# A change to a kernel

A Trainium2 kernel in Tile. Each change is traced through the code before it is run; then its result is given, and at the end why.

## The inputs

From the reference program:

~~~python
D_MODEL = 1024
BATCH = 1
SEQ = 512
DEPTH = 2
DEC_BATCH = 8
DEC_SEQ = 8
PAST_LEN = 4096
PAGE_SIZE = 128
N_MIXERS = 2
N_A = (DEPTH + 1) // 2
N_B = DEPTH // 2
A_WIDTH = 2 * D_MODEL
A_CONV = 3
B_WIDTH = 2 * D_MODEL
B_CONV = 4
B_HEADS = 4
B_DK = B_WIDTH // B_HEADS
B_DV = B_WIDTH // B_HEADS
B_CHUNK = 64
RMS_EPS = 1e-6
LN_EPS = 1e-5
kernel_name = "hybrid_shortconv_mlstm_step"
_drawn_inputs = setup_inputs
def setup_inputs(seed: int = 0) -> dict:
    key = jax.random.key(seed)
    ks = jax.random.split(key, 24)
    f32 = jnp.float32
    def nrm(k, shape, scale):
        return jax.random.normal(k, shape, f32) * scale
    ig_bias = nrm(ks[19], (N_B, B_HEADS), 0.1)
    fg_bias = jnp.linspace(3.0, 6.0, B_HEADS, dtype=f32)[None, :] + nrm(ks[20], (N_B, B_HEADS), 0.01)
    return {
        'x_prompt': nrm(ks[0], (BATCH, SEQ, D_MODEL), 1.0),
        'x_sample': nrm(ks[1], (DEC_BATCH, DEC_SEQ, D_MODEL), 1.0),
        'state_conv_a': nrm(ks[2], (N_A, DEC_BATCH, A_CONV - 1, A_WIDTH), 1.0),
        'state_conv_b': nrm(ks[3], (N_B, DEC_BATCH, B_CONV - 1, B_WIDTH), 1.0),
        'state_C': nrm(ks[4], (N_B, DEC_BATCH, B_HEADS, B_DK, B_DV), B_DK ** -0.5),
        'state_n': nrm(ks[5], (N_B, DEC_BATCH, B_HEADS, B_DK), B_DK ** -0.5),
        'state_m': nrm(ks[6], (N_B, DEC_BATCH, B_HEADS), 1.0),
        'norm_w': 1.0 + nrm(ks[7], (DEPTH, D_MODEL), 0.02),
        'final_norm_w': 1.0 + nrm(ks[8], (D_MODEL,), 0.02),
        'a_w_in': nrm(ks[9], (N_A, D_MODEL, 4 * A_WIDTH), D_MODEL ** -0.5),
        'a_conv_w': nrm(ks[10], (N_A, A_CONV, A_WIDTH), A_CONV ** -0.5),
        'a_w_out': nrm(ks[11], (N_A, A_WIDTH, D_MODEL), A_WIDTH ** -0.5),
        'b_w_in': nrm(ks[12], (N_B, D_MODEL, 2 * B_WIDTH), D_MODEL ** -0.5),
        'b_conv_w': nrm(ks[13], (N_B, B_CONV, B_WIDTH), B_CONV ** -0.5),
        'b_conv_b': nrm(ks[14], (N_B, B_WIDTH), 0.02),
        'b_w_q': nrm(ks[15], (N_B, B_WIDTH, B_HEADS * B_DK), B_WIDTH ** -0.5),
        'b_w_k': nrm(ks[16], (N_B, B_WIDTH, B_HEADS * B_DK), B_WIDTH ** -0.5),
        'b_w_v': nrm(ks[17], (N_B, B_WIDTH, B_HEADS * B_DV), B_WIDTH ** -0.5),
        'b_w_if': nrm(ks[18], (N_B, 3 * B_WIDTH, 2 * B_HEADS), (3 * B_WIDTH) ** -0.5),
        'b_b_if': jnp.concatenate([ig_bias, fg_bias], axis=-1),
        'b_skip': 1.0 + nrm(ks[21], (N_B, B_WIDTH), 0.02),
        'b_onorm_w': 1.0 + nrm(ks[22], (N_B, B_WIDTH), 0.02),
        'b_w_out': nrm(ks[23], (N_B, B_WIDTH, D_MODEL), B_WIDTH ** -0.5),
    }
def setup_inputs(seed=0):
    import zlib
    import numpy as np
    out = dict(_drawn_inputs(seed))
    spreads = {}
    factors = {}
    for name, (base, spread) in spreads.items():
        noise = np.random.default_rng([zlib.crc32(name.encode()), seed]).standard_normal(out[name].shape)
        drawn = base * np.exp(spread * noise) if base else spread * noise
        out[name] = __import__('jax').numpy.asarray(drawn.astype(out[name].dtype))
    for name, factor in factors.items():
        out[name] = (out[name] * factor).astype(out[name].dtype)
    return out
~~~

## The kernel

This version passes the check below. Parts that the changes do not touch are left out, as marked.

~~~python
from collections import deque
from contextlib import ExitStack, nullcontext
import numpy as np
import concourse.bass as bass
from concourse import mybir
F32 = mybir.dt.float32
F32R = mybir.dt.float32r
BF16 = mybir.dt.bfloat16
AF = mybir.ActivationFunctionType
ALU = mybir.AluOpType
PSUM = bass.MemoryType.PSUM
DRAM = bass.MemoryType.DRAM
P = 128
# ... lines 14 to 16 left out
NW = W // P
NH = 4
NP = 512
NS = 64
NT = NP + NS
BIG = 2.0 ** 100
KSCALE = 512.0 ** -0.5
HALVES = ((0, 256, 256), (256, 576, 512))
COLS = {}
_n = 0
for _name, _cnt in (("norm0", 8), ("norm1", 8), ("fin", 8), ("ca0", 16), ("ca1", 16), ("ca2", 16),
                    ("cb0", 16), ("cb1", 16), ("cb2", 16), ("cb3", 16), ("cbias", 16), ("skip", 16),
                    ("onorm", 16), ("eps", 1)):
    COLS[_name] = _n
    _n += _cnt
NCOL = _n
CST = {}
_n = 0
for _name, _cnt in (("ident", 128), ("ones", 128), ("causal", 128), ("smask", 256), ("sel", 64),
                    ("seln", 4), ("gmask", 4), ("k_low", 1), ("v_low", 1), ("v_one", 2)):
    CST[_name] = (_n, _cnt)
    _n += _cnt
NCST = _n
N_SLOT = 70
HT = NT // 2
PACE = 3.45
NSQ = 4
H0 = 4
H1 = 2
# ... lines 46 to 54 stand in the diff
WARM = 28
KEEP = 3
def trunk(tc, io):
    nc = tc.nc
    ctx = ExitStack()
    with ctx:
        act = ctx.enter_context(tc.tile_pool(name="act", bufs=N_SLOT))
        wpool = ctx.enter_context(tc.tile_pool(name="wpool", bufs=2))
        const = ctx.enter_context(tc.tile_pool(name="const", bufs=1))
        small = ctx.enter_context(tc.tile_pool(name="small", bufs=2))
        accs = [None, None]
        bank_tag = ["blk"]
        def accumulators(name, blocks=None):
            for i in (1,) if blocks is None else (1, 0):
                if accs[i] is not None:
                    accs[i][0].close()
                    accs[i] = None
            for i in (0, 1) if blocks else (1,):
                stack = ctx.enter_context(ExitStack())
                accs[i] = stack, stack.enter_context(tc.tile_pool(name=f"{name}{i}", bufs=4, space=PSUM))
        loads = {}
        def load_buffers(tag, name, bufs=None):
            for t in ("C", "raw") if tag == "raw" else ("C",):
                if t in loads:
                    loads.pop(t)[0].close()
            stack = ctx.enter_context(ExitStack())
            loads[tag] = stack, stack.enter_context(tc.tile_pool(name=name, bufs=1)), bufs
        def load_tile(name, tag):
            uid[0] += 1
            return loads[tag][1].tile([P, 2, 512], F32, name=f"{name}{uid[0]}", tag=tag, bufs=loads[tag][2])
        dram = ctx.enter_context(tc.tile_pool(name="dram", bufs=1, space=DRAM))
        uid = [0]
        layer0 = [False]
        def X(n=NT, name="x"):
            uid[0] += 1
            if layer0[0]:
                return loads["C"][1].tile([P, n], F32, name=f"{name}{uid[0]}", tag="X", bufs=7)
            if name == "pu":
                return T(n, name=name)
            return loads["C"][1].tile([P, n], F32, name=f"{name}{uid[0]}", tag=name, bufs=3 if name == "ws" else 1)
        def T(n=NT, dt=F32, name="t"):
            uid[0] += 1
            SLOTS[f"{name}{uid[0]}"] = n
# ... lines 98 to 106 stand in the diff
        def bank(name="b"):
            uid[0] += 1
            return accs[bank_tag[0] == "b1"][1].tile([P, 512], F32, name=f"{name}{uid[0]}", tag=bank_tag[0], bufs=4)
        def S(shape, dt=F32, name="s", bufs=2):
            uid[0] += 1
            return small.tile(shape, dt, name=f"{name}{uid[0]}", tag=name, bufs=bufs)
        def flat(acc, n=NT):
            return acc[:, 256:256 + n]
        load = nc.sync.dma_start
        store = nc.sync.dma_start
        store_act = nc.scalar.dma_start
        add_load = nc.gpsimd.dma_start
        cols = const.tile([P, NCOL], F32, name="cols")
        cst = const.tile([P, NCST], F32, name="cst")
# ... lines 121 to 123 left out
        def c(name, a=0, b=None):
            o, n = CST[name]
            return cst[:, o + a:o + (n if b is None else b)]
        last_hi, last_act = [], [None]
        def split(src, scale=None, n=NT):
            hi, lo = R(n, "hi"), R(n, "lo")
            if scale is None:
                nc.scalar.copy(hi, src)
                nc.vector.tensor_tensor(lo, src, hi.bitcast(F32), ALU.subtract)
            else:
                last_hi[:] = [nc.scalar.activation(hi, src, AF.Copy, scale=scale).ins]
                nc.vector.scalar_tensor_tensor(lo, src, scale, hi.bitcast(F32), ALU.mult, ALU.subtract)
# ... lines 136 to 140 left out
        work = deque()
        def run(n=1):
            for _ in range(min(n, len(work))):
                work.popleft()()
# ... lines 145 to 150 left out
        def tick(us):
            if clock[1] is not None:
                clock[0] += us
                while stream and clock[0] >= clock[1]:
                    clock[0] -= clock[1]
                    stream.popleft()[1]()
                    if len(stream) == 64 - NEARLY:
                        clock[1] = PACE
        def weight_tile():
            return load_tile("wr", "raw").rearrange("p a (k x) -> p (a k) x", x=P)
        def split_weights(raw, i, keep=False):
            if keep:
                hi, lo = [R(512, n).rearrange("p (k x) -> p k x", x=P) for n in ("kh", "kl")]
            else:
                uid[0] += 1
                hi = wpool.tile([P, 4, P], F32R, name=f"wh{uid[0]}", tag="hi", bufs=4)
                lo = wpool.tile([P, 4, P], F32R, name=f"wl{uid[0]}", tag="lo", bufs=4)
# ... lines 168 to 174 left out
        def weights(chunk, keep=False, raw=None):
            if raw is None:
                raw = raw_weights(chunk)
            return [split_weights(raw, i, keep) for i in range(2)]
        def step(acc, w, xs, k, first, last, parts=HALVES):
            hi, lo = w[k // 4]
            xh, xl = xs[k]
            for p, (a, x) in enumerate(((hi, xh), (hi, xl), (lo, xh))):
                for i, j, o in parts:
                    nc.tensor.matmul(acc[:, o:o + j - i], a[:, k % 4, :], x[:, i:j], start=(first and k == 0 and p == 0),
                                     stop=(last and k == 7 and p == 2))
        def products(acc, w, xs, first, last, pops=(), parts=HALVES, hook=None):
            fence = nullcontext
            for k in range(8):
                if hook and hook[0] == k:
                    ins = hook[1]()
                    fence = lambda: tc.issue_after(ins)
                with fence():
                    step(acc, w, xs, k, first, last, parts)
                if k in pops:
                    run()
                tick(0.735 if len(parts) == 2 else 0.36)
        def gemm(chunk0, nchunk, xs, pops=()):
            acc = mm("acc")
            for c_ in range(nchunk):
                products(acc, weights(chunk0 + c_), xs[8 * c_:8 * c_ + 8], c_ == 0, c_ == nchunk - 1, pops)
            return acc
        def parts_of(src):
            uid[0] += 1
            n = src.shape[1]
            hi, lo = [wpool.tile([P, n, P], F32R, name=f"w{t[0]}{uid[0]}", tag=t if n == 4 else t[0] + "x",
                                 bufs=4 if n == 4 else 2) for t in ("hi", "lo")]
# ... lines 207 to 216 left out
        def blocks_of(a, b, b11, xb):
            (ah, al), (bh, bl), (xh, xl) = a, b, xb
            f, g = slice(0, HT), slice(HT, NT)
            return {"t1": (ah[:, f], al[:, f]), "t2": (ah[:, g], al[:, g]), "t3": (bh[:, f], bl[:, f]),
                    "t4": (bh[:, g], bl[:, g]), "b11": b11, "b21": (xh[:, f], xl[:, f]), "b22": (xh[:, g], xl[:, g])}
        def forms(xa, xb):
            a, b = mixed(xa, xb)
            o = R(name="hl")
# ... lines 225 to 228 left out
        def block_sums(r1, r2, n):
            a11, a12, a21, a22 = [r[:, i:n:2, :] for r in (r1, r2) for i in range(2)]
            s1, s2 = ([X(512, name="ws").rearrange("p (k x) -> p k x", x=P) for _ in range(2)] if n == 8 else
# ... lines 232 to 235 left out
        def block_weights(c1, c2, six=False):
            if layer0[0]:
# ... lines 238 to 241 left out
                s1, s2 = [X(512, name="ws").rearrange("p (k x) -> p k x", x=P) for _ in range(2)]
# ... lines 243 to 255 left out
        def block_pair(c1, c2, fs, xs, out1, out2, add, mid=None, then=None, pops=0, groups=None,
                       behind=()):
            if groups is None:
                groups, behind = ahead_of.pop((c1, c2))
# ... lines 260 to 265 left out
            def product(bank_, block_, form, start):
                ws = [parts_of(g[block_]) for g in groups]
                for n, (w, g) in enumerate(zip(ws, fs)):
                    for j, forms_ in enumerate(g):
                        hi, lo = forms_[form]
                        for i, (a, x) in enumerate(((w[0], hi), (w[0], lo), (w[1], hi))):
# ... lines 272 to 281 left out
            nc.scalar.activation(by, bx, AF.Copy, scale=-1.0)
            run(pops)
# ... lines 284 to 287 left out
            run(pops)
# ... lines 289 to 294 left out
            run(pops)
            if pops:
# ... lines 297 to 304 left out
            run(pops)
            product(by, a22, "t4", False)
            run(pops)
# ... lines 308 to 334 left out
            if pops:
# ... lines 336 to 343 left out
        def mark(w, x):
            for b in [block("mark") for _ in range(4)]:
                nc.tensor.matmul(b, w, x, start=True, stop=True)
        def plain(ba, bb, chunk, xs, start, w=()):
            w = w or weights(chunk)
            n = 4 * len(w)
            for k in range(n):
                (hi, lo), (xh, xl) = w[k // 4], xs[k]
                for i, (a, x) in enumerate(((hi, xh), (hi, xl), (lo, xh))):
# ... lines 353 to 355 left out
                if k % 2:
                    run()
                    if n == 8:
                        drip()
        def gemm_pair(c1, c2, fs, xs, out1, out2, mid=None, then=None, pops=0):
            if (c1, c2) not in ahead_of:
                block_weights(c1, c2)
            block_pair(c1, c2, fs, xs, out1, out2, False, mid, then, pops)
        def gemm_first(c1, c2, fs, xs, out1, out2, mid, then):
# ... lines 365 to 370 left out
            work.extend([lambda: None, *mid])
            block_pair(c1, c2, fs[0:4], None, out1, out2, True, then=then, pops=1)
# ... lines 373 to 380 left out
        def rms_columns(ssq, b, fast=False):
            n = ssq[0].shape[1] // b
            sums = bank("sums")[0:b, 0:n]
            for j, t in enumerate(ssq):
# ... lines 385 to 389 left out
            r = S([P, 4], name="rs")[0:b, 0:n]
            if fast:
                nc.scalar.activation(r, sums, AF.Abs_reciprocal_sqrt, bias=col("eps")[0:b, :], scale=1.0 / D)
# ... lines 393 to 399 left out
        def rms_spread(r):
            b, n = r.shape
            diag = T(b * n, name="diag")[0:b, :].rearrange("p (i t) -> p i t", t=b)
            acc = bank("rms")[:, 0:b * n]
# ... lines 404 to 408 left out
        def conv_steps(cv, u, ext, taps):
# ... lines 410 to 412 left out
            def first():
                nc.scalar.activation(cv, u, AF.Copy, scale=taps[h])
# ... lines 415 to 428 left out
        def warm_up(n):
            b = bank("warm")
            for _ in range(n):
# ... lines 432 to 440 left out
        raw01 = [weight_tile() for _ in range(2)]
# ... lines 442 to 449 left out
        acc01 = [mm("acc") for _ in range(2)]
        for k in range(KD):
# ... lines 452 to 456 left out
            for c_ in range(2):
                step(acc01[c_], w01[c_], h1, k, True, True)
# ... lines 459 to 461 left out
        w2 = weights(2)
# ... lines 463 to 466 left out
        def raw_product(acc, w=None):
            if w is not None:
                products(acc, w, h1, True, True)
# ... lines 470 to 478 left out
        with tc.issue_after(raw_product(acc01[1])):
            w3 = weights(3)
            for k in range(NSQ, KD):
                sumsq(ssq, xs[k], False)
        raw_product(mm("acc"), w2)
        rc = [rms_columns([ssq[:, 288 * i:288 * i + 288]], 96) for i in range(2)]
        first_blocks(0)
        raw_product(mm("acc"), w3)
# ... lines 487 to 496 left out
        for f in range(NW):
# ... lines 498 to 508 left out
            work.append(gated)
            work.extend(conv_steps(cv, u, ext_f, [col("ca0", f), col("ca1", f), col("ca2", f)]))
            work.append(saved)
# ... lines 512 to 515 left out
            if f + 1 < NW:
                cx = [T(name="cx") if f < 11 else X(name="cx") for _ in range(2)]
            if f == 0:
                for i in range(2):
                    acc = mm("acc")
                    products(acc, weights(4 + i), h1, True, True)
# ... lines 522 to 526 left out
            elif f + 1 < NW:
                block_pair(4 * f + 4, 4 * f + 5, fs, None, *cx, False, pops=1)
            run(len(work))
            if 0 < f < NW - 2:
                block_weights(4 * f + 8, 4 * f + 9)
            def product(i):
                if f == 0:
                    return raws[i]
                acc = mm("acc")
                products(acc, weights(4 * f + i, raw=zb[i - 2]), h1, True, True)
# ... lines 537 to 556 left out
        h2 = []
        for m in range(KD):
            acc = gemm(64 + 2 * m, 2, ya)
# ... lines 560 to 563 left out
            h2.append(split(x, col("norm1", m)))
# ... lines 565 to 569 left out
        for f in range(2):
            acc = gemm(80 + f, 1, h2)
# ... lines 572 to 578 left out
        for f in range(NW):
# ... lines 580 to 586 left out
            else:
                acc = gemm(80 + f, 1, h2)
# ... lines 589 to 613 left out
            if f >= LAG:
                for _ in range(5):
# ... lines 616 to 619 left out
        def gates(group, tiles):
            w = S([P, P], name="wif")
            later_load(out=w, in_=io["wif"][group])
            for a, b, _ in HALVES:
                g = bank("g")
# ... lines 625 to 637 left out
        def by_token(t, dup, scale, prompt, sample):
            pa, pb = bank("ta"), bank("tb")
# ... lines 640 to 644 left out
            nc.scalar.activation(ta, pa, AF.Copy, scale=scale)
            nc.vector.tensor_scalar(tb, pb[:, 0:256], scale, None, ALU.mult)
# ... lines 647 to 665 left out
        def tokens(h, dt, v):
            dup = T(256, name="dup")
            spread(v, dup)
            s = slice(128 * dt, 128 * dt + 128)
            work.append(lambda: by_token(v, dup, 1.0, vps[h][:, :, s], vss[h][:, :, s]))
        for h in range(NH):
            vt = []
            for dt in (0, 2):
                f = 4 * h + dt
                pair = [T(name="v") for _ in range(2)]
                gemm_pair(96 + 2 * f, 98 + 2 * f, fm, xm, *pair, mid=[lambda j=j: mixed_blocks(j) for j in range(4)] if f == NW - 2 else None,
                          then=(100 + 2 * f, 102 + 2 * f) if f < NW - 2 else (176, 178))
                for i, v in enumerate(pair):
                    vt.append(v)
                    tokens(h, dt + i, v)
                if 4 <= f < 12:
                    work.extend(lambda f=8 + f - 4 + i: xc.append(split(later_tile(f))) for i in range(2))
            work.append(lambda h=h, vt=vt: gates(h, vt))
        assert not slow
# ... lines 685 to 688 left out
        def query_norm(st, dt, q):
            if dt == 0:
                st["qn"] = S([P, P], name="qn", bufs=3)
# ... lines 692 to 703 left out
        def unit(h, u, dt):
            uid[0] += 1
# ... lines 706 to 711 left out
        def query_state(st, ct, i):
            u, dt = divmod(i, 4)
            if i == 0:
                st["q"] = bank("qa")
# ... lines 716 to 719 left out
            if i == 7:
                pn = bank("qn")
# ... lines 722 to 726 left out
        def scores(st, dt):
            if dt == 0:
                st["s"] = [bank("s") for _ in range(3)]
# ... lines 730 to 732 left out
            for p, (a, b) in enumerate(((kh, qh), (kh, ql), (kl, qh))):
# ... lines 734 to 739 left out
        def sample_scores(st, u):
# ... lines 741 to 745 left out
            if u == 1:
                ss = [T(512, name="S") for _ in range(3)]
                nc.scalar.activation(ss[0], sb[0], AF.Copy, scale=KSCALE)
                nc.vector.tensor_scalar(ss[1], sb[1], KSCALE, None, ALU.mult)
                nc.scalar.activation(ss[2], sb[2], AF.Copy, scale=KSCALE)
# ... lines 751 to 755 left out
        def second_norm(ms):
            for m in ms:
                nc.vector.scalar_tensor_tensor(xs[m], xs[m], col("norm1", m), rb, ALU.mult, ALU.mult)
                h2.append(split(xs[m]))
        h2 = []
        met = [(h, i) for h in FAR for i in range(8)]
        waiting = []
        def meet(h, i):
            query_state(heads[h], waiting.pop(), i)
# ... lines 765 to 769 left out
        for h in (3, 0, 1, 2):
            st = heads[h]
            for dt in range(4):
                f = 4 * h + dt
                k, q = T(name="k"), T(name="q")
                def next_stage():
# ... lines 776 to 779 left out
                    run(len(work))
# ... lines 781 to 783 left out
                then = next(((128 + 4 * g, 130 + 4 * g, True) for i, g in enumerate(order) if i and order[i - 1] == f), None)
                if (h, dt) == (3, 0):
                    gemm_first(128 + 4 * f, 130 + 4 * f, fc, xc, k, q, [lambda j=j: mixed_load(j) for j in (4, 5)], then)
                else:
                    gemm_pair(128 + 4 * f, 130 + 4 * f, fc, xc[4:], k, q, mid=[next_stage] if (h, dt) == (2, 3) else None, then=then, pops=1)
# ... lines 789 to 793 left out
                work.append(lambda k=k, dup=dup, h=h, dt=dt: by_token(
# ... lines 795 to 801 left out
                    st["qp"].append(qpt.rearrange("p (d x) -> p d x", d=2))
                query_norm(st, dt, q)
                for u in range(2):
                    nc.gpsimd.tensor_copy(
                        st["qp"][-1][:, dt % 2, 128 * u:128 * u + 128].rearrange("p (g x) -> p g x", x=32)[:, :, 8 * u:8 * u + 8],
                        q[:, NP + 32 * u:NP + 32 * u + 32].rearrange("p (g t) -> p g t", t=8))
            work.append(lambda h=h, t=st["kt"]: gates(4 + h, t))
            work.append(lambda h=h, t=st["qt"]: gates(8 + h, t))
            if h == 2:
                break
            if h == 3:
                waiting.append(unit(3, 0, 0))
            work.extend(lambda st=st, dt=dt: scores(st, dt) for dt in range(4))
            work.extend(lambda st=st, u=u: sample_scores(st, u) for u in range(2))
# ... lines 816 to 833 stand in the diff
                last_silu[:] = [nc.scalar.activation(out, src, AF.Silu).ins]
        def silu_table():
            with tc.issue_after(last_exp[0].ins):
                table.append(nc.scalar.preload_act_table_set("silu_and_others").ins)
            raw_z.extend(t for h in range(NH) for t in zs[h])
        keep = T(name="keep")
        load(out=keep[0:16, :], in_=io["keep"])
        G = {}
        def bt(ap):
            return ap.rearrange("p (b t) -> p b t", t=8)
        def gt(ap):
            return ap.rearrange("p (g t) -> p g t", t=8)
        rows = [T(name=n)[0:16, :] for n in ("ig", "fg", "t1", "lf")]
        rows += [T(512, name="bun"), T(384, name="bs"), T(256, name="sm")[0:16, :]]
# ... lines 848 to 850 left out
        Rs, Rp, pick = R(name="Rs"), R(128, name="Rp"), const.tile([48, 16], F32R, name="pick")
        for t in (Rs, Rp, pick):
            nc.scalar.activation(t[0:48, :], cst[0:48, 0:t.shape[1]], AF.Copy, scale=0.0)
        for i in (0, 32):
            nc.scalar.copy(pick[i:i + 16, :], ident[i:i + 16, i:i + 16])
        def gate_rows():
# ... lines 857 to 859 left out
            for a, b, _ in HALVES:
                g = bank("gs")
# ... lines 862 to 865 left out
            nc.scalar.activation(t1, t1, AF.Exp, scale=-1.0)
# ... lines 867 to 873 left out
            for b in range(8):
                s = slice(NP + 8 * b, NP + 8 * b + 8)
# ... lines 876 to 881 left out
            nc.scalar.activation(bun[32:48, :], M[:, 0:NP], AF.Exp, scale=-1.0)
# ... lines 883 to 888 left out
            nc.scalar.activation(s_t, M[:, NP:NT], AF.Exp, scale=-1.0)
            for u in range(2):
                tok = slice(32 * u, 32 * u + 32)
# ... lines 892 to 903 left out
            dw = S([16, 4, 8], name="dw", bufs=1)
# ... lines 905 to 907 left out
        def gate_columns():
            pc = bank("pc")
            for i in range(4):
                nc.tensor.transpose(pc[:, 80 * i:80 * i + 80], G["bun"][0:80, 128 * i:128 * i + 128], ident[0:80, 0:80])
            colp = S([P, 320], name="colp", bufs=1)
            nc.vector.tensor_copy(colp, pc[:, 0:320])
            pc = bank("pc")
# ... lines 915 to 918 left out
            cols_ = S([P, 272], name="cols", bufs=1)
# ... lines 920 to 922 left out
        masks = R(512, name="masks")
# ... lines 924 to 927 left out
        def decay_scores(h, t):
# ... lines 929 to 932 left out
            d, e = bank("d"), T(512, name="e")
            for _, a, b, jt in [x for x in blocks if x[0] == t]:
# ... lines 935 to 939 left out
            if t == 2:
                for u in range(2):
                    s = slice(256 + 128 * u, 384 + 128 * u)
# ... lines 943 to 945 left out
            if h not in Sc:
                Sc[h] = fetched.pop(("S", h))
            nc.vector.tensor_tensor(Sc[h][t], Sc[h][t], e, ALU.mult)
        seln = const.tile([P, 4], F32R, name="seln")
        with tc.issue_after(last_q):
            nc.scalar.copy(seln, c("seln"))
        def stack(src, scale, lows, out):
            hi = R(512, "sth")[:, 0:src.shape[1]]
            if scale is not None:
                nc.scalar.activation(src, src, AF.Copy, scale=scale)
# ... lines 956 to 968 left out
        def value_stack(h):
            st = heads[h]
            st["vst"] = []
            for raw in fetched.pop(("vs", h)):
                o = R(514, "vst")
                stack(raw, None, c("v_low"), o[:, 0:512])
                nc.scalar.copy(o[:, 512:514], c("v_one"))
                st["vst"].append(o)
        def key_stack(h, u):
            st = heads[h]
            raw, = fetched.pop(("ks", h, u))
            o = R(512, "kst")
            stack(raw, G["s"][:, 1 + u, 32 + 4 * h:33 + 4 * h], c("k_low"), o)
            pn = bank("pn")
            for dt in range(4):
                nc.tensor.matmul(pn[:, 4 * dt:4 * dt + 4], o[:, 128 * dt:128 * dt + 128], seln, start=True, stop=True)
            t = S([P, 4, 4], name="ns")
            nc.gpsimd.tensor_tensor(t, nst[:, h, u], G["dec"][:, 8 * h + 4 * u:8 * h + 4 * u + 4].unsqueeze(1)
                                    .broadcast_to([P, 4, 4]), ALU.mult)
            nc.vector.tensor_tensor(nst[:, h, u], pn[:, 0:16].rearrange("p (d g) -> p d g", g=4), t, ALU.add)
            st[u] = [R(512, "km") for _ in range(4)]
            for g, t in enumerate(st[u]):
                nc.scalar.activation(t, o.bitcast(F32), AF.Copy, scale=c("gmask", g, g + 1))
        ORDER = (2, 0, 1, 3)
        units = [(h, u, dt) for h in ORDER for u in range(2) for dt in range(4)]
        halves = {}
        behind = []
        def load_half(n):
            if n < 2 * len(units):
                h, u, dt = units[n // 2]
                i = n % 2
                uid[0] += 1
                t = load_tile("c", "C")
                later_load(out=t, in_=io["cs"][(h * 2 + u) * 4 + dt][:, 2 * i:2 * i + 2])
                halves[n] = t
        def store_half(after=None):
            while behind:
                n, t = behind.pop(0)
                h, u, dt = units[n // 2]
# ... lines 1008 to 1011 left out
        def piece(n):
# ... lines 1013 to 1015 left out
            if i == 0:
                if "vst" not in st:
                    value_stack(h)
                if u not in st:
                    key_stack(h, u)
                m = n // 8 + 1
                j = (ORDER[m // 2], m % 2) if m < 8 else None
                if dt == 0 and j:
                    fetch(("ks", *j), kss[j[0]][:, j[1], :])
                    if j[1] == 0 and "vst" not in heads[j[0]] and ("vs", j[0]) not in fetched:
                        fetch_stack(j[0])
                if dt == 3 and j:
                    key_stack(*j)
                if h == 2:
                    query_state(st, [halves[n], halves[n + 1]], 4 * u + dt)
            load_half(n + 2)
            kst, vst, dec, ct = st[u], st["vst"][u], G["dec"], halves.pop(n)
            o = 8 * h + 4 * u + 2 * i
            for j in range(2):
                r = bank("r")
                nc.tensor.matmul(r, kst[2 * i + j][:, 128 * dt:128 * dt + 128], vst[:, 0:512], start=True, stop=True)
                ins = nc.vector.scalar_tensor_tensor(ct[:, j, :], ct[:, j, :], dec[:, o + j:o + j + 1], r,
                                                     ALU.mult, ALU.add).ins
                if j == 0:
                    store_half(ins)
            behind.append((n, ct))
            if n == 2 * len(units) - 1:
                store_half()
        stream.extend((units[n // 2][0], lambda n=n: piece(n)) for n in range(2 * len(units)))
        def finish(h):
            while any(x[0] == h for x in stream):
                stream.popleft()[1]()
        def prep_values(h, jt):
            t = fetched[("v", h)][jt]
            a, b = R(514, "vh"), R(512, "vl")
            nc.scalar.copy(a[:, 0:512], t)
            nc.scalar.copy(a[:, 512:514], c("ones", 0, 2))
            nc.vector.tensor_tensor(b, t, a[:, 0:512].bitcast(F32), ALU.subtract)
            heads[h].setdefault("v", []).append((a, b))
        def prep_scores(h, t):
# ... lines 1056 to 1059 left out
            else:
                st["pst"] = R(256, "pst")
                stack(Sc[h][2][:, 256:512], None, c("k_low"), st["pst"])
        def preps(h):
            work.extend(lambda jt=jt: prep_values(h, jt) for jt in range(4))
            work.extend(lambda t=t: prep_scores(h, t) for t in range(4))
            work.append(lambda: "vst" in heads[h] or value_stack(h))
        def weighted_keys(h, dt):
            t, = fetched.pop(("k", h, dt))
            hi, lo = R(512, "hi"), R(512, "lo")
            for i in range(4):
                s, w = slice(128 * i, 128 * i + 128), G["cols"][:, 64 + 4 * h + 81 * i:65 + 4 * h + 81 * i]
                nc.scalar.activation(hi[:, s], t[:, s], AF.Copy, scale=w)
                nc.vector.scalar_tensor_tensor(lo[:, s], t[:, s], w, hi[:, s].bitcast(F32), ALU.mult, ALU.subtract)
            heads[h][("kw", dt)] = hi, lo
        def wide(acc, w3, vs, first, last):
            (wh, wl), (vh, vl) = w3, vs
            for p, (w, b) in enumerate(((wh, vh), (wl, vh), (wh, vl))):
                n = 258 if p < 2 else 256
                ends = dict(start=(first and p == 0), stop=(last and p == 2))
                nc.tensor.matmul(acc[:, 256:512], w, b[:, 0:256], **ends)
                nc.tensor.matmul(acc[:, 512:512 + n], w, b[:, 256:256 + n], skip_group_check=True, **ends)
# ... lines 1082 to 1088 stand in the diff
                wide(acc, [x[:, o:o + 128] for x in st["p"][t]], st["v"][jt], jt == 0, jt == it)
                tick(0.7)
            t = T(514, name="num")
            nc.scalar.copy(t, flat(acc, 514))
            nums.append(t)
        def sample_numerators(h):
            st = heads[h]
            qc = qcs[h]
# ... lines 1097 to 1103 stand in the diff
                nc.tensor.matmul(acc[:, 512:770], w, v[:, 256:514], start=(u == 0), stop=(u == 1))
            nc.vector.tensor_tensor(qc, flat(acc, 513), qc, ALU.add)
            st["nums"].append(qc)
        def head_norm(h):
            nums = heads[h]["nums"]
            mv = S([P, 5, 2], name="mv")
            ln = S([P, 6, 5], name="ln")
            md, rq, vv, sc, em, tt = [ln[:, i, :] for i in range(6)]
            for i in range(5):
                st6 = S([P, 6], name="st6")
                nc.vector.bn_stats(st6, nums[i][:, 0:512])
                nc.vector.bn_aggr(mv[:, i, :], st6)
                nc.gpsimd.tensor_copy(md[:, i:i + 1], nums[i][:, 512:513])
            nc.vector.scalar_tensor_tensor(md, md, -1.0, md, ALU.mult, ALU.max)
# ... lines 1118 to 1126 left out
            for i in range(5):
                if i % 2:
                    nc.scalar.activation(nums[i][:, 0:512], nums[i][:, 0:512], AF.Identity, bias=tt[:, i:i + 1],
                                         scale=sc[:, i:i + 1])
# ... lines 1131 to 1133 left out
        y2 = [None] * NW
        def head_out(h, et):
            nums = heads[h]["nums"]
            f = 4 * h + et
            if zs[h][et] in raw_z:
                silu(zs[h][et], zs[h][et])
            if et == 0:
                pb = bank("hb")
                for i in range(4):
                    nc.tensor.transpose(pb[:, 128 * i:128 * i + 128], nums[4][:, 128 * i:128 * i + 128], ident)
                for i in range(4):
                    y2[f + i] = T(name="y2")
                    nc.scalar.activation(
                        y2[f + i][:, NP:NT].rearrange("p (u g t) -> p u g t", u=2, t=8),
                        pb[:, 128 * i:128 * i + 128].rearrange("p (g x) -> p g x", x=32)[:, :, 0:16]
                        .rearrange("p g (u t) -> p u g t", u=2), AF.Copy, scale=col("onorm", f + i))
            pa = bank("ha")
            for it in range(4):
                nc.tensor.transpose(pa[:, 128 * it:128 * it + 128], nums[it][:, 128 * et:128 * et + 128], ident)
            o = y2[f]
            last_y[:] = [nc.scalar.activation(o[:, 0:NP], pa, AF.Copy, scale=col("onorm", f)).ins]
            x, = fetched.pop(("x", f))
            z = zs[h][et]
            nc.vector.scalar_tensor_tensor(o, x, col("skip", f), o, ALU.mult, ALU.add)
            nc.vector.tensor_tensor(o, o, z, ALU.mult)
            y2[f] = o
        def split_out(f):
# ... lines 1161 to 1167 stand in the diff
            t = T(514, name="cp")
            nc.scalar.copy(t, flat(acc, 514))
            store_act(out=io["cp_out"][4 * h + dt], in_=t)
        def fetch_keys(h, dt):
            fetch(("k", h, dt), kps[h][dt])
# ... lines 1173 to 1186 stand in the diff
        if 0 in far:
            fetch(("S", 0), *far[0])
        fetch_values(0)
        fetch_stack(0)
        fetch_stack(2)
        fetch(("ks", 2, 0), kss[2][:, 0, :])
        load_half(0)
        load_half(1)
        gate_rows()
        st = heads[2]
        work.extend(lambda dt=dt: scores(st, dt) for dt in range(4))
        work.extend(lambda u=u: sample_scores(st, u) for u in range(2))
        z_tile((2, 5))
        z_tile((1, 3, 5, 7))
        value_stack(0)
        value_stack(2)
        work.append(gate_columns)
        z_tile((4,))
        clock[:] = EARLY, EARLY
        for jt in range(4):
            prep_values(0, jt)
        for dt in range(2):
            fetch_keys(0, dt)
        def decays(h):
            work.extend(lambda t=t: decay_scores(h, t) for t in range(3))
        decays(0)
        z_tile((1, 3, 5))
        if 1 in far:
            fetch(("S", 1), *far[1])
        decays(1)
# ... lines 1217 to 1228 stand in the diff
            if h == 0:
                fetch(("S", 3), *far[3])
            if h in (0, 3):
                sample_numerators(h)
                head_norm(h)
            if h < 3 and "vst" not in heads[h + 1] and ("vs", h + 1) not in fetched:
# ... lines 1235 to 1241 stand in the diff
                    weighted_keys(h, dt + 2)
                if h == 2:
                    split_out(dt)
# ... lines 1245 to 1288 stand in the diff
        cuts = [slice(0, 320), slice(320, NT)]
        ssq = T(name="ssq")
        sq = [None, None]
        def second_half(m, w, parts, hook=None):
            acc = mm("acc")
            products(acc, w, y2[8:16], True, True, parts=[(cuts[i].start, cuts[i].stop, 512 * i) for i in parts],
                     hook=hook)
            for i in parts:
                x = x2[m][:, cuts[i]]
                n = x.shape[1]
                nc.vector.tensor_tensor(x, acc[:, 512 * i:512 * i + n], x, ALU.add)
                sq[i] = ssq[:, cuts[i]] if m == 0 else T(n, name="sq")
                nc.scalar.activation(sq[i], x, AF.Square)
                if 0 < m < KD - 1:
# ... lines 1303 to 1310 left out
        def final(i):
            if i == 0:
                for m in range(KD):
                    x = x2[m][:, cuts[0]]
# ... lines 1315 to 1317 left out
            for m, k in ((0, 2), (2, 2), (4, 2), (6, 1), (7, 1)):
                y = T(512, name="y")[:, 0:256 * k].rearrange("p (k t) -> p k t", t=256)
                for j in range(k):
                    nc.vector.scalar_tensor_tensor(y[:, j, :], x2[m + j][:, cuts[1]], col("fin", m + j), spread[1],
# ... lines 1322 to 1324 left out
        def ahead(m):
            while len(wk) < min(m + AHEAD, KD):
                wk.append(weights(209 + 2 * len(wk), keep=len(wk) >= KD - KEEP))
# ... lines 1328 to 1343 left out
def _consts():
    p = np.arange(P)
    cst = np.zeros((P, NCST), np.float32)
    def put(name, a):
        o, n = CST[name]
        cst[:, o:o + n] = a
    put("ident", np.eye(P))
    put("ones", 1.0)
    put("causal", np.where(p[None, :] >= p[:, None], 0.0, -BIG))
    g, s, t = p // 32, (p // 8) % 4, p % 8
    q = np.arange(P)
    m = np.empty((P, 2, P))
    for u in range(2):
        ok = (q[None, :] // 32 == g[:, None]) & ((q[None, :] // 8) % 4 == u) & (q[None, :] % 8 >= t[:, None])
        m[:, u] = np.where(ok, 0.0, -BIG)
    put("smask", m.reshape(P, 256))
    r = np.arange(16) // 4
    sel = np.zeros((P, 64), np.float32)
    sel[:, 0:16] = p[:, None] % 32 == r[None, :]
    sel[:, 32:48] = p[:, None] % 32 == 4 + r[None, :]
    put("sel", sel)
    put("seln", ((g[:, None] == np.arange(4)[None, :]) & (s[:, None] % 2 == 0)).astype(np.float32))
    put("gmask", (g[:, None] == np.arange(4)[None, :]).astype(np.float32))
    ka, va = (s < 2).astype(np.float32), (s % 2 == 0).astype(np.float32)
    put("k_low", (ka - 1)[:, None])
    put("v_low", (va - 1)[:, None])
    put("v_one", va[:, None])
    keep = np.ones((16, NT), np.float32)
    for i in range(16):
        keep[i, :128 * (i % 4) + 1] = 0.0
    keep[:, NP::8] = 0.0
    dmask = (np.arange(4)[None, :, None] * 4 == np.arange(16)[:, None, None]) * np.ones((1, 1, 8))
    return cst, keep, dmask.reshape(16, 32).astype(np.float32)
def _chunks(w):
    k, m = w.shape
    return w.reshape(k // D, KD, P, m // P, P).transpose(3, 0, 2, 1, 4)
def _arrays(a):
    f = {n: np.asarray(v) for n, v in a.items()}
    x = np.concatenate([f["x_prompt"].reshape(NP, D), f["x_sample"].reshape(NS, D)], 0)
# ... lines 1383 to 1385 left out
    kq = np.stack([_chunks(f["b_w_k"][0]), _chunks(f["b_w_q"][0])], 1)
    wts = np.concatenate([t.reshape(-1, P, KD, P) for t in (
# ... lines 1388 to 1390 left out
    cols = np.zeros((P, NCOL), np.float32)
    def put(name, v):
        v = v.reshape(-1, P).T
        cols[:, COLS[name]:COLS[name] + v.shape[1]] = v
    put("norm0", f["norm_w"][0])
    put("norm1", f["norm_w"][1])
    put("fin", f["final_norm_w"])
    for j in range(3):
        put(f"ca{j}", f["a_conv_w"][0, j])
    for j in range(4):
        put(f"cb{j}", f["b_conv_w"][0, j])
    put("cbias", f["b_conv_b"][0])
    put("skip", f["b_skip"][0])
    put("onorm", f["b_onorm_w"][0])
    cols[:, COLS["eps"]] = 1e-6
    def ext(st):
        n = st.shape[1]
        e = np.zeros((4, P, 4, 8, 8 + n), np.float32)
# ... lines 1409 to 1411 left out
    wp = np.zeros((3, 4, P, 4, 32), np.float32)
    wp[..., :8] = wif.transpose(0, 1, 3, 2, 4)
    cst, keep, dmask = _consts()
    g16 = np.zeros((16, 42), np.float32)
    bif = f["b_b_if"][0]
    g16[:, 0] = np.repeat(bif[:4], 4)
    g16[:, 1] = np.repeat(bif[4:], 4)
    g16[:, 2:10] = np.repeat(f["state_m"][0].T, 4, 0)
    g16[:, 10:] = dmask
    cs = f["state_C"][0].reshape(2, 4, 4, 4, P, 512).transpose(2, 0, 3, 4, 1, 5)
    ns = f["state_n"][0].reshape(2, 4, 4, 4, P).transpose(4, 2, 0, 3, 1)
# ... lines 1423 to 1431 left out
def _results(r):
# ... lines 1433 to 1435 left out
    C = r["cs_out"].reshape(4, 2, 4, P, 4, 512).transpose(1, 4, 0, 2, 3, 5).reshape(8, NH, 512, 512)
    n = r["n_out"].reshape(P, NH, 2, 4, 4).transpose(2, 4, 1, 3, 0).reshape(8, NH, 512)
    cp = r["cp_out"].reshape(NH, 512, 514)
    m = r["m_out"][::4]
    out = (
# ... lines 1441 to 1443 left out
        cp[..., :512][None, None], C[None], cp[..., 512][None, None], n[None],
        m[:, NP - 1].reshape(1, 1, NH), m[:, NP + 7::8].T.reshape(1, 8, NH),
    )
    return tuple(np.ascontiguousarray(o) for o in out)
def kernel(**inputs):
# ... lines 1449 to 1452 left out
    arrays = {n: np.ascontiguousarray(v) for n, v in _arrays(inputs).items()}
# ... lines 1454 to 1462 left out
~~~

## The check

Each version is built for the chip and then run in the instruction-level simulator with its race detector on. The run must end, and the outputs must be finite and agree with the reference within bounds. A version can fail by a data race, a semaphore race, a deadlock, NaN or inf, wrong values, a read of memory that it has not written, or a refusal by the build. The simulator fills memory that was never written with NaN and refuses most reads of bytes that still belong to an earlier tile. Tile gives a tile its slot at its first write; tiles of one tag take their slots in the order in which the code first writes them, while other ready work may be reordered; a deadlock over slots is found when the kernel is built.

## Change 1, to the kernel above

~~~diff
--- before.py
+++ after.py
@@ -46,9 +46,7 @@
 WARM2 = 14
 LAG = 6
 AHEAD = 2
-FH = 2
 SECOND = tuple(range(2, 16))
-FI = 1
 EARLY = 3.45
 NEARLY = 10
 SLOTS = {}
@@ -98,9 +96,13 @@
             return act.tile([P, n], dt, name=f"{name}{uid[0]}", tag="T")
         def R(n=NT, name="r"):
             return T(n, F32R, name)
-        def mm(name="mm"):
+        side = []
+        def mm(name="mm", tag=None):
             uid[0] += 1
-            return accs[1][1].tile([P, 1024], F32, name=f"{name}{uid[0]}", tag="mm", bufs=2)
+            if side:
+                side[0] = tag or ("nm" if side[0] == "mm" else "mm")
+            return accs[1][1].tile([P, 1024], F32, name=f"{name}{uid[0]}", tag=side[0] if side else "mm",
+                                   bufs=1 if side else 2)
         def block(name="blk"):
             uid[0] += 1
             return accs[0][1].tile([P, 512], F32, name=f"{name}{uid[0]}", tag="blk", bufs=4)[:, 0:HT]
@@ -816,18 +818,41 @@
             if h in (3, 0, 1):
                 slow.extend(lambda h=h, i=i: meet(h, i) for i in range(8))
         accumulators("acc2", False)
+        side.append("nm")
         load_buffers("raw", "raw2", 2)
         load_buffers("C", "states2", 6)
         zs = {h: [] for h in range(NH)}
-        def z_tile(pops=()):
-            f = sum(len(x) for x in zs.values())
-            acc = gemm(192 + f, 1, h2, pops)
+        zn, going = [0], []
+        def z_steps(tag=None):
+            f = zn[0]
+            zn[0] += 1
+            w, acc = weights(192 + f), mm("acc", tag)
+            for k in range(8):
+                step(acc, w, h2, k, True, True)
+                tick(0.735)
+                if k < 7:
+                    yield
             z = T(name="z")
             if table:
                 silu(z, flat(acc))
             else:
                 nc.scalar.copy(z, flat(acc))
             zs[f // 4].append(z)
+        def z_tile(pops=()):
+            assert not going
+            for k, _ in enumerate(z_steps()):
+                if k in pops:
+                    run()
+            if 7 in pops:
+                run()
+        def between(n, steps, pop=False):
+            for _ in range(n):
+                if not going:
+                    going.append(steps("mm"))
+                if next(going[0], True):
+                    going.pop()
+                if pop:
+                    run()
         table, last_silu, raw_z, last_y = [], [], [], []
         def silu(out, src):
             with tc.issue_after(last_y[0] if last_y and out is src else table[0]):
@@ -1082,7 +1107,7 @@
         def numerators(h, it):
             st = heads[h]
             nums = st.setdefault("nums", [])
-            acc = mm("num")
+            acc = mm("num", "nm")
             for jt in range(it + 1):
                 t, o = ((0, 0), (1, 0), (2, 0), (1, 384))[jt]
                 o += 128 * (it - jt)
@@ -1097,7 +1122,7 @@
             if "vst" not in st:
                 value_stack(h)
             nc.vector.tensor_scalar(qc, qc, G["s"][:, 0, 64 + 4 * h:65 + 4 * h], None, ALU.mult)
-            acc = mm("num")
+            acc = mm("num", "nm")
             for u in range(2):
                 w, v = st["pst"][:, 128 * u:128 * u + 128], st["vst"][u]
                 nc.tensor.matmul(acc[:, 256:512], w, v[:, 0:256], start=(u == 0), stop=(u == 1))
@@ -1161,7 +1186,7 @@
             y2[f] = split(y2[f])
         def final_state(h, dt):
             st = heads[h]
-            acc = mm("cp")
+            acc = mm("cp", "nm")
             for jt in range(4):
                 wide(acc, [x[:, 128 * jt:128 * jt + 128] for x in st[("kw", dt)]], st["v"][jt], jt == 0, jt == 3)
                 tick(0.7)
@@ -1173,14 +1198,26 @@
         x2 = []
         def fetch_x(m):
             fetch(("x1", m), x1s[m], n=NT)
-        def first_half(m, pops=()):
+        def first_steps(tag=None):
+            m = len(x2)
+            x2.append(None)
             if m + 1 < KD:
                 fetch_x(m + 1)
             x, = fetched.pop(("x1", m))
-            acc = mm("acc")
-            products(acc, weights(208 + 2 * m), y2[0:8], True, True, pops)
+            w, acc = weights(208 + 2 * m), mm("acc", tag)
+            for k in range(8):
+                step(acc, w, y2[0:8], k, True, True)
+                tick(0.735)
+                if k < 7:
+                    yield
             nc.vector.tensor_tensor(x, flat(acc), x, ALU.add)
-            x2.append(x)
+            x2[m] = x
+        def first_half(pops=()):
+            for k, _ in enumerate(first_steps()):
+                if k in pops:
+                    run()
+            if 7 in pops:
+                run()
         with tc.issue_after(last_q):
             nc.scalar.preload_act_table_set("natural_log_exp_and_others")
         run(len(work))
@@ -1217,12 +1254,11 @@
         work.extend(lambda t=t: prep_scores(0, t) for t in range(4))
         z_tile((0, 1, 2, 3, 4, 5, 6))
         for h in range(NH):
+            steps = z_steps if h < 3 else first_steps
             for it in range(4):
                 numerators(h, it)
                 run(h == 3)
-            if h == 3:
-                for m in range(FH, FH + FI):
-                    first_half(m)
+                between(2, steps)
             for dt in range(2):
                 weighted_keys(h, dt)
                 fetch_keys(h, dt + 2)
@@ -1235,7 +1271,6 @@
                 fetch_stack(h + 1)
             if h == 0:
                 decays(2)
-                z_tile((1, 3, 5))
             for dt in range(4):
                 final_state(h, dt)
                 if dt < 2:
@@ -1245,44 +1280,43 @@
                 run(h == 3)
                 if dt == 1 and h < 3:
                     fetch_values(h + 1)
+                between(2, steps, h == 0)
             for f in range(4 * h, 4 * h + 4):
                 fetch(("x", f), xcs[f], n=NT)
             if h == 3:
                 break
             if h == 0:
                 decays(3)
-                preps(1)
-                z_tile((1, 3, 5, 6, 7))
-                run(3)
+            preps(h + 1)
+            if h == 0:
+                z_tile(range(8))
+                run(len(work))
                 silu_table()
             else:
-                preps(h + 1)
                 if h == 2:
                     work.extend(lambda f=f: split_out(f) for f in range(4, 8))
-                z_tile((1, 3, 5, 7))
-                z_tile((1, 3, 5, 7))
+                z_tile(range(8))
                 if h == 2:
                     finish(h)
+                run(len(work))
                 sample_numerators(h)
                 head_norm(h)
-                z_tile((1, 3, 5, 7))
             for dt in range(2):
                 fetch_keys(h + 1, dt)
             work.extend(lambda h=h, et=et: head_out(h, et) for et in range(4))
-            z_tile((0, 1, 2, 3, 4, 5, 6, 7))
-            if h == 2:
+            if h < 2:
+                z_tile(range(8))
+            else:
                 work.append(lambda: "vst" in heads[3] or value_stack(3))
                 work.extend(lambda f=f: split_out(f) for f in range(8, 12))
                 fetch_x(0)
-                for m in range(FH):
-                    first_half(m, (0, 2, 4, 6))
+                for m in range(2):
+                    first_half((0, 2, 4, 6))
         run(len(work))
-        for m in range(FH + FI, 4):
-            first_half(m)
         work.extend(lambda et=et: head_out(3, et) for et in range(4))
         work.extend(lambda f=f: split_out(f) for f in range(12, 16))
         for m in range(4, KD):
-            first_half(m, (0, 3, 6))
+            first_half((0, 3, 6))
         run(len(work))
         with tc.issue_after(last_silu[0]):
             nc.scalar.preload_act_table_set("abs_reciprocal_sqrt_and_small")
~~~

### Trace

1. Hunks in order.
- Constants: `FH`, `FI` removed.
- `mm`: once `side` is non-empty, the `[P, 1024]` accumulators of `accs[1]` use two tags, "mm" and "nm", with `bufs=1` each.
- After `accumulators("acc2", False)`: `side.append("nm")`. `z_tile` is built on the generator `z_steps`. `between` and `going` are new.
- `numerators`, `sample_numerators`, `final_state`: the accumulator is pinned to "nm".
- `first_half` is built on the generator `first_steps`, and `x2` gets a `None` placeholder.
- Head loop: `between(2, steps)` follows each `numerators` and each `final_state`. The `z_tile` and `first_half` calls are recounted, `preps` is moved, `run(len(work))` is added.

2. PSUM space. A tile of 1024 fp32 is 4 KiB per partition, two banks. Before: one tag with 2 slots, 4 banks. After: two tags with 1 slot each, 4 banks. The pool acc2 is new at the line before `side.append`, so no earlier `bufs=2` tile of "mm" lies in it. `bank()` uses `accs[0]` unless `bank_tag[0] == "b1"`, as before. The total stays the same.

3. Generator length. `z_steps` yields after k = 0..6. The eighth `next` runs k = 7, writes `z` and ends. A yield gives `None`, which is falsy. The end gives the default `True`, and `going.pop()` runs. Four calls of `between(2, ...)` make 8 advances, so a tile begun after `numerators(h, 0)` ends after `numerators(h, 3)`. The `final_state` loop likewise holds exactly one tile. `going` is empty at every `z_tile`, so `assert not going` holds. In `z_tile`, pops 0..6 fire at the yields and pop 7 after the loop, which gives 8 runs for `range(8)`.

4. Count of z tiles. Five come before the loop: (2,5), (1,3,5,7), (4,), (1,3,5), (0..6), f = 0..4.
- h = 0: two interleaved, two `z_tile`, f = 5..8.
- h = 1: four more, f = 9..12.
- h = 2: two interleaved, one `z_tile`, f = 13..15.

That is 16 tiles, chunks 192..207, as in the old count 5 + 3 + 4 + 4. `head_out(0)` needs f 0..3, `head_out(1)` f 4..7, `head_out(2)` f 8..11 and `head_out(3)` f 12..15; each exists before its lambda is queued. No two z generators overlap, so `zs[f // 4].append(z)` keeps order.

5. Count of first halves. m = 0, 1 at the end of h = 2, m = 2 among the numerators of h = 3, m = 3 among its final states, m = 4..7 after the loop. `m = len(x2)` gives 0..7 and chunks 208..222. `fetch_x(0)` precedes m = 0, and each generator fetches m + 1 before the next one pops it. `x2[m] = x` replaces every placeholder before `second_half`.

6. Are `y2[0:8]` split before m = 0 reads them? `split_out(0..3)` runs in the `final_state` loop of h = 2; `head_out(0)` ran in the last `z_tile` of h = 0. `split_out(4..7)` is queued at h = 2 and drained by `run(len(work))`. It needs `head_out(1)`, whose four items ran on an empty queue under the 8 pops of the last `z_tile` of h = 1. All eight entries are pairs when `first_half` starts.

7. Work queue.
- Before the loop, `decays(1)` 3 and `prep_scores(0)` 4 meet 7 pops, as before.
- h = 0: `decays(2)` queues 3 items, popped by the first three advances with `pop=True`. Old code queued them at the same point.
- `decays(3)` 3 and `preps(1)` 9 make 12 items: 8 pops, then `run(len(work))`. All Exp work precedes `silu_table()`.
- h = 1: `preps(2)` is drained before `sample_numerators(1)`. `prep_values` pops nothing and reads `fetched[("v", h)]`, fetched at dt == 1.
- h = 2: `head_out(2)` 4, `value_stack` 1, `split_out(8..11)` 4 make 9 items. Two `first_half` give 8 pops, and `run(h == 3)` takes the ninth.

8. Table order. Tiles f = 0..7 are copied raw and all complete before `silu_table()`, which puts them in `raw_z`. Tiles 8..15 take `silu(z, flat(acc))`, which is issued after `table[0]`. No generator is open across the table load.

9. PSUM slot cycle? `z_steps("mm")` holds "mm" open across three `numerators` on "nm". Each "nm" tile is released by `nc.scalar.copy(t, flat(acc, 514))`, which does not depend on the z tile. `sample_numerators` and `final_state` also use "nm" only. The pieces run from `tick` use `bank`. The two tags are separate tiles, so a `start=True` in one leaves the other's written-bits alone; the Trainium skill, "PSUM — Partial Sum Buffer", limits that clearing to the bank written. Untagged calls alternate from `side[0]`. With one slot a repeated tag waits for the earlier reader, which stands earlier in program order. The next "mm" tile after the numerators waits only for `z`'s evacuation, already issued.

10. Weight slots. `weights()` takes two "hi" and two "lo" tiles out of 4 each, and one "raw" out of 2. The generator holds them across interleaved work. The printed `numerators`, `wide`, `final_state`, `weighted_keys` and `piece` take no `wpool` tile; `stack` uses `R`. The next `weights()` comes only after the previous tile's last step. No cycle forms here.

11. `second_half` calls `mm("acc")`, which alternates two single slots, the equal of the old two. One accumulator is written and read per call. Lines 1328 to 1343, which call it, are left out.

12. Slots of tag "T" (`N_SLOT = 70`). A z tile takes its slot at the end of its generator. At the end of h = 0 there are 9 z tiles against 8 before, and f = 5 arrives right after the numerators rather than after `head_norm(0)`. At the end of h = 1 there are 13 against 12. At h = 2 the count is 16, and `h2` (16 tiles) is released earlier than before. `preps(h + 1)` is now fully drained before `head_norm(h)`, as the 8 pops plus later pops nearly did before; all 8 value tiles, the score parts and `nums` are live together with one more z. At h = 3, `x1` tiles 3 and 4 are fetched slightly earlier, with `h2` gone. The peak is one or two tiles higher around h = 0 and h = 1. The old peak cannot be formed, because `fetch` and part of `prep_scores` are left out. An overflow would be a slot deadlock at build.

13. Ticks. The number of `tick` calls is preserved, but their order moves, so `piece` runs at other points. `finish(2)` still precedes `sample_numerators(2)`, which needs the `query_state` results of head 2. `piece` builds `vst` and key stacks on demand from fetched items, and the `"vst" not in` guards are unchanged.

14. Weighing. The counts of z tiles, first halves and queue items all agree, and the PSUM size is unchanged. The riskiest new access is the open "mm" group across "nm" matmuls, closed by `mm("num", "nm")`, `mm("cp", "nm")` and `steps("mm")`. The remaining risk is one or two more live "T" tiles against 70, which would show as a deadlock at build and which the printed lines do not establish. The forecast is a pass.

Verdict before the run: it passes the check (chance of passing: 66 in 100).

### Result

The version deadlocked.

~~~text
DeadlockException: Deadlock detected!
Tile ns2633_17868 (needed by I-17869, InstTensorTensor from kernel.py::1011) is waiting for a slot of tag 'ns' of pool 'small' (bufs=2); all of that tag's slots are held by ns2440_16863, ns2529_17349.
Tile c2480_17071 (needed by I-17072, InstDMACopy from kernel.py::142) is waiting for a slot of tag 'C' of pool 'states2' (bufs=6); all of that tag's slots are held by c2383_16620, c2388_16666, c2409_16761, c2448_16883, c2461_16971, c2473_17028.
Tile num2465_16994 (needed by I-16995, InstMatmult from kernel.py::1105) is waiting for a slot of tag 'nm' of pool 'acc21' (bufs=1); all of that tag's slots are held by acc2436_16846.
Tile kst2437_16853 (needed by I-16857, InstTensorScalarPtr from kernel.py::982) is waiting for a slot of tag 'T' of pool 'act' (bufs=70); all of that tag's slots are held by S2199_15715, S2200_15716, S2201_15717, hi2109_15216, hi2111_15221, hi2113_15226, hi2115_15231, hi2117_15236, hi2119_15241, hi2121_15246, hi2123_15251, hi2419_16805, hi2421_16809, hi2423_16813, km2311_16245, km2312_16246, km2313_16247, km2314_16248, ld2331_16333, ld2332_16335, ld2333_16337, ld2352_16442, ld2392_16677, ld2393_16679, ld2394_16681, ld2395_16683, ld2431_16832, ld2432_16834, lo2110_15217, lo2112_15222, lo2114_15 [cut]
Tile acc2512_17246 (needed by I-17247, InstMatmult from kernel.py::186) is waiting for a slot of tag 'mm' of pool 'acc21' (bufs=1); all of that tag's slots are held by acc2470_17013.
Tile wh2591_17622 (needed by I-17624, InstTensorCopy from kernel.py::170) is waiting for a slot of tag 'hi' of pool 'wpool' (bufs=4); all of that tag's slots are held by wh2510_17238, wh2511_17242, wh2556_17468, wh2557_17472.
Tile wr2668_18019 (needed by I-18020, InstDMACopy from kernel.py::175) is waiting for a slot of tag 'raw' of pool 'raw2' (bufs=2); all of that tag's slots are held by wr2590_17620, wr2614_17757.
If the tiles on a
  line 1493, in kernel: with tile.TileContext(nc, schedule_with_timeline_sim=True) as tc:
~~~

## Trying a fix

Step 12 left this risk open. `kst2437` needs one of tag "T"'s 70 slots; its number follows `acc2436`, head 0's last `z_tile`, on "nm". `num2465` waits for `acc2436`, whose `z` stands behind `kst2437`. The holder list is cut. The change finished one more z and, through `run(len(work))`, all of `preps(1)` before `head_out(0)` could free anything. Repair: release first, expand afterwards, at head 1 too.

~~~diff
--- before.py
+++ after.py
@@ -1288,5 +1288,6 @@
             if h == 0:
                 decays(3)
-            preps(h + 1)
+            if h == 2:
+                preps(3)
             if h == 0:
                 z_tile(range(8))
@@ -1306,5 +1307,7 @@
             work.extend(lambda h=h, et=et: head_out(h, et) for et in range(4))
             if h < 2:
+                preps(h + 1)
                 z_tile(range(8))
+                run(len(work))
             else:
                 work.append(lambda: "vst" in heads[3] or value_stack(3))
~~~

At `kst2437` the value tiles and scores of head 1 are still unsplit, likely about eight slots fewer. The first four pops then run `head_out(0)`, which frees five `nums`, four z and four x tiles against four `y2`. The next four prepare values, and `run(len(work))` finishes the other five items before `numerators`. `decays(3)` still precedes `silu_table()`. The new risk is head 1's final states, where two more z tiles live beside a key stack, near 70. Chance of passing: 66 in 100.

The patched version passed the check.

The run confirms that the order fits; not run on a chip. The try's account of `preps(1)` needs one correction: in the passing kernel, too, the queue held all of `preps(1)` ahead of `head_out(0)`. Change 1 only drained its last four items before the last `z_tile` of h = 0 instead of inside it, so the order of these two alone is not the fault. It measures neither the "likely about eight slots", a guess that rests on the left-out `prep_scores`, nor the total near 70, nor head 1's move alone. The patch cures the fault for the check. It gives up some spreading of the queued work: `z_tile(range(8))` before `silu_table()` pops three decay items, head 1's pops none, and five prep items drain unspread. `preps(3)` keeps the early place.

## Why change 1 failed

The rule is that tiles of one tag are first written in code order, so a write that waits for a slot holds back the later ones of its tag. Here the slots that the later code would free come too late.

From `clock[:] = EARLY, EARLY` the printed ticks give 3.45 + 5 × 5.88 + 26 × 0.7 = 51.05 before the last `z_tile` of h = 0. Its first tick makes 51.785, past 15 × 3.45 = 51.75, so `piece(14)` runs `if dt == 3 and j: key_stack(*j)` before any pop.

The live "km" tiles do not help. The `r` banks of their matmuls share a tag with `pn` and come after it in the code, and the matmuls into `pn` read the waiting key stack.

In the passing kernel 51.05 is reached only after `head_out(0)`, with one z tile fewer before it. The patched version keeps the tick and holds fewer tiles at it.

On a chip. The build stops while the instructions are being ordered, so no program exists and nothing reaches a chip.

The trace in hindsight. Step 12 named the right resource, "An overflow would be a slot deadlock at build", but sized the growth as "one or two tiles higher" from z tiles and `preps`. It never counted `R(512, "kst")`, "sth" and the four "km" tiles of `key_stack`.

Step 12 also says that `preps(h + 1)` is drained "before `head_norm(h)`"; at h = 0, where the build failed, `head_norm(0)` stands under `if h in (0, 3):`, ahead of `preps(1)`. The place that counts is ahead of `head_out(0)`, and that order is what the patched version turns round.

Step 13 was right that "The number of `tick` calls is preserved, but their order moves". It checked only that `piece` finds its data and did not count the slots that the move needs. In the old order `piece(14)` fell in the numerators of head 1, after the releases.

The exact total against 70 needs `fetch` and `prep_scores`, which are left out, but the move onto the peak was computable. Step 9 was false in saying that each "nm" tile is released by `nc.scalar.copy(t, flat(acc, 514))`: the untagged accumulator of the last `z_tile` of h = 0 also lands on "nm", and its release needs `z = T(name="z")` to get a slot.

To carry over. When a change moves `tick`-paced work in a kernel with one large shared tag, add up the ticks to find where each multi-tile allocation now lands, and check whether it comes before the code that frees slots. Where slots are short and the data allow it, queue the work that frees slots ahead of the work that expands tiles. An accumulator whose evacuation writes a new tile of that tag can join the cycle.
